# Rescheduling of the first norm product and the S5 input-weight setup over the early projection steps

A Trainium2 kernel in raw Bass, reviewed for correctness before it was run.

## The reference

~~~python
import math
import jax, jax.numpy as jnp
from jax import lax
import numpy as np
D_MODEL = 2048
BATCH = 1
SEQ = 256
DEPTH = 1
BW = D_MODEL // 4
N_BRANCH = 3
HG_HEADS = 4
HG_DIM = BW // HG_HEADS
HG_CHUNK = 16
S5_GROUP = 16
S5_GROUPS = BW // S5_GROUP
S5_STATE = 64
DT_MIN = 0.001
DT_MAX = 0.1
SB_HEADS = 4
SB_DIM = BW // SB_HEADS
SB_BLOCK = 128
D_FF = 256 * ((8 * D_MODEL // 3 + 255) // 256)
CONV_W = 3
EPS = 1e-6
IN_COLS = 8 * BW + N_BRANCH * D_MODEL
kernel_name = "hybrid_hgrn2_s5_stickbreak_block"
def rms_norm(x, g):
    xf = x.astype(jnp.float32)
    y = xf * lax.rsqrt(jnp.mean(xf * xf, axis=-1, keepdims=True) + EPS)
    return (y * g.astype(jnp.float32)).astype(x.dtype)
def hgrn2_mixer(q, f_logit, i_in, g, lb, norm_g):
    f32 = jnp.float32
    B_, L_, _ = q.shape
    nc = L_ // HG_CHUNK
    lb = lb.astype(f32)
    logf = jnp.logaddexp(jnp.log(lb), jnp.log1p(-lb) + jax.nn.log_sigmoid(f_logit.astype(f32)))
    k = -jnp.expm1(logf)
    def to_chunks(t):
        return t.astype(f32).reshape(B_, nc, HG_CHUNK, HG_HEADS, HG_DIM).transpose(1, 0, 3, 2, 4)
    qc, kc, vc, lfc = to_chunks(q), to_chunks(k), to_chunks(i_in), to_chunks(logf)
    causal = jnp.tril(jnp.ones((HG_CHUNK, HG_CHUNK), dtype=bool))
    def step(S, inp):
        qb, kb, vb, lfb = inp
        b = jnp.cumsum(lfb, axis=2)
        diff = b[:, :, :, None, :] - b[:, :, None, :, :]
        decay = jnp.exp(jnp.where(causal[:, :, None], diff, -jnp.inf))
        scores = jnp.einsum('bhtd,bhsd,bhtsd->bhts', qb, kb, decay)
        o = scores @ vb + jnp.einsum('bhtd,bhde->bhte', qb * jnp.exp(b), S)
        b_last = b[:, :, -1:, :]
        S_new = jnp.exp(b_last[:, :, 0, :, None]) * S + jnp.einsum(
            'bhsd,bhse->bhde', kb * jnp.exp(b_last - b), vb)
        return S_new, o
    S0 = jnp.zeros((B_, HG_HEADS, HG_DIM, HG_DIM), f32)
    _, o = lax.scan(step, S0, (qc, kc, vc, lfc))
    o = o.transpose(1, 0, 3, 2, 4).reshape(B_, L_, HG_HEADS, HG_DIM)
    o = o * lax.rsqrt(jnp.mean(o * o, axis=-1, keepdims=True) + EPS)
    o = o.reshape(B_, L_, BW) * norm_g.astype(f32) * jax.nn.silu(g.astype(f32))
    return o.astype(q.dtype)
def s5_mixer(u, a_re, a_im, b_re, b_im, c_re, c_im, d_skip, log_dt, w_glu):
    f32 = jnp.float32
    B_, L_, _ = u.shape
    uf = u.astype(f32)
    ug = uf.reshape(B_, L_, S5_GROUPS, S5_GROUP)
    dt = jnp.exp(log_dt.astype(f32))[:, None]
    lr, li = a_re.astype(f32), a_im.astype(f32)
    mag = jnp.exp(lr * dt)
    ab_re, ab_im = mag * jnp.cos(li * dt), mag * jnp.sin(li * dt)
    den = lr * lr + li * li
    nr, ni = ab_re - 1.0, ab_im
    z_re = (nr * lr + ni * li) / den
    z_im = (ni * lr - nr * li) / den
    br, bi = b_re.astype(f32), b_im.astype(f32)
    bb_re = z_re[..., None] * br - z_im[..., None] * bi
    bb_im = z_re[..., None] * bi + z_im[..., None] * br
    bu_re = jnp.einsum('gnc,blgc->blgn', bb_re, ug)
    bu_im = jnp.einsum('gnc,blgc->blgn', bb_im, ug)
    a_sc_re = jnp.broadcast_to(ab_re, bu_re.shape)
    a_sc_im = jnp.broadcast_to(ab_im, bu_im.shape)
    def combine(e1, e2):
        a1r, a1i, b1r, b1i = e1
        a2r, a2i, b2r, b2i = e2
        return (a2r * a1r - a2i * a1i, a2r * a1i + a2i * a1r,
                a2r * b1r - a2i * b1i + b2r, a2r * b1i + a2i * b1r + b2i)
    _, _, xs_re, xs_im = lax.associative_scan(combine, (a_sc_re, a_sc_im, bu_re, bu_im), axis=1)
    y = (jnp.einsum('gcn,blgn->blgc', c_re.astype(f32), xs_re)
         - jnp.einsum('gcn,blgn->blgc', c_im.astype(f32), xs_im))
    y = y.reshape(B_, L_, BW) + d_skip.astype(f32) * uf
    a = jax.nn.gelu(y)
    hg = a @ w_glu.astype(f32)
    out = hg[..., :BW] * jax.nn.sigmoid(hg[..., BW:])
    return out.astype(u.dtype)
def stick_breaking_mixer(q, k, v, q_g, k_g):
    f32 = jnp.float32
    B_, L_, _ = q.shape
    def heads(t):
        return t.astype(f32).reshape(B_, L_, SB_HEADS, SB_DIM).transpose(0, 2, 1, 3)
    qh = rms_norm(heads(q), q_g)
    kh = rms_norm(heads(k), k_g)
    vh = heads(v)
    nb = L_ // SB_BLOCK
    scale = SB_DIM ** -0.5
    outs = []
    for i in range(nb):
        n = i + 1
        qb = qh[:, :, i * SB_BLOCK:(i + 1) * SB_BLOCK]
        kb = kh[:, :, :n * SB_BLOCK].reshape(B_, SB_HEADS, n, SB_BLOCK, SB_DIM)
        vb = vh[:, :, :n * SB_BLOCK].reshape(B_, SB_HEADS, n, SB_BLOCK, SB_DIM)
        q_pos = i * SB_BLOCK + jnp.arange(SB_BLOCK)
        k_pos = jnp.arange(n * SB_BLOCK).reshape(n, SB_BLOCK)
        mask = k_pos[None] < q_pos[:, None, None]
        z = jnp.einsum('bhqd,bhnkd->bhqnk', qb, kb) * scale
        log_keep = jnp.where(mask, jax.nn.log_sigmoid(-z), 0.0)
        within = lax.cumsum(log_keep, axis=4, reverse=True) - log_keep
        blk_tot = jnp.sum(log_keep, axis=4)
        later = lax.cumsum(blk_tot, axis=3, reverse=True) - blk_tot
        w = jnp.where(mask, jnp.exp(jax.nn.log_sigmoid(z) + within + later[..., None]), 0.0)
        outs.append(jnp.einsum('bhqnk,bhnkd->bhqd', w, vb))
    o = jnp.concatenate(outs, axis=2)
    o = o.transpose(0, 2, 1, 3).reshape(B_, L_, BW)
    return o.astype(q.dtype)
def causal_depthwise_conv(u, w):
    return lax.conv_general_dilated(
        u, w[:, None, :].astype(u.dtype), window_strides=(1,), padding=[(CONV_W - 1, 0)],
        dimension_numbers=('NWC', 'WIO', 'NWC'), feature_group_count=u.shape[-1])
def setup_inputs(seed: int = 0) -> dict:
    key = jax.random.key(seed)
    ks = jax.random.split(key, 24)
    f32 = jnp.float32
    nrm = lambda k, shape, s: jax.random.normal(k, shape, f32) * s
    gain = lambda k, shape: 1.0 + 0.02 * jax.random.normal(k, shape, f32)
    return {
        "x": nrm(ks[0], (BATCH, SEQ, D_MODEL), 1.0),
        "w_in": nrm(ks[1], (DEPTH, D_MODEL, IN_COLS), D_MODEL ** -0.5),
        "norm_mix_g": gain(ks[2], (DEPTH, D_MODEL)),
        "hg_lb_logits": nrm(ks[3], (DEPTH, BW), 0.1),
        "hg_norm_g": gain(ks[4], (DEPTH, BW)),
        "s5_a_re": -0.5 + nrm(ks[5], (DEPTH, S5_GROUPS, S5_STATE), 0.01),
        "s5_a_im": math.pi * jnp.arange(S5_STATE, dtype=f32) + nrm(ks[6], (DEPTH, S5_GROUPS, S5_STATE), 0.01),
        "s5_b_re": nrm(ks[7], (DEPTH, S5_GROUPS, S5_STATE, S5_GROUP), (2 * S5_GROUP) ** -0.5),
        "s5_b_im": nrm(ks[8], (DEPTH, S5_GROUPS, S5_STATE, S5_GROUP), (2 * S5_GROUP) ** -0.5),
        "s5_c_re": nrm(ks[9], (DEPTH, S5_GROUPS, S5_GROUP, S5_STATE), (2 * S5_STATE) ** -0.5),
        "s5_c_im": nrm(ks[10], (DEPTH, S5_GROUPS, S5_GROUP, S5_STATE), (2 * S5_STATE) ** -0.5),
        "s5_d": nrm(ks[11], (DEPTH, BW), 1.0),
        "s5_log_dt": jax.random.uniform(ks[12], (DEPTH, S5_GROUPS), f32, math.log(DT_MIN), math.log(DT_MAX)),
        "s5_w_glu": nrm(ks[13], (DEPTH, BW, 2 * BW), BW ** -0.5),
        "sb_q_g": gain(ks[14], (DEPTH, SB_DIM)),
        "sb_k_g": gain(ks[15], (DEPTH, SB_DIM)),
        "w_branch": nrm(ks[16], (DEPTH, N_BRANCH, BW, D_MODEL), BW ** -0.5),
        "w_out": nrm(ks[17], (DEPTH, D_MODEL, D_MODEL), D_MODEL ** -0.5),
        "norm_ffn_g": gain(ks[18], (DEPTH, D_MODEL)),
        "w_up": nrm(ks[19], (DEPTH, D_MODEL, 2 * D_FF), D_MODEL ** -0.5),
        "conv_w": nrm(ks[20], (DEPTH, CONV_W, 2 * D_FF), CONV_W ** -0.5),
        "w_down": nrm(ks[21], (DEPTH, D_FF, D_MODEL), D_FF ** -0.5),
    }
def reference(x, w_in, norm_mix_g, hg_lb_logits, hg_norm_g, s5_a_re, s5_a_im, s5_b_re, s5_b_im,
              s5_c_re, s5_c_im, s5_d, s5_log_dt, s5_w_glu, sb_q_g, sb_k_g, w_branch, w_out,
              norm_ffn_g, w_up, conv_w, w_down):
    lb_all = jnp.cumsum(jax.nn.softmax(hg_lb_logits.astype(jnp.float32), axis=0), axis=0)
    lb_all = lb_all - lb_all[0:1]
    split_at = [BW * i for i in range(1, 9)]
    for l in range(DEPTH):
        h = rms_norm(x, norm_mix_g[l])
        proj = h @ w_in[l]
        hq, hf, hi, hg, su, sq, sk, sv, gates = jnp.split(proj, split_at, axis=-1)
        o_a = hgrn2_mixer(hq, hf, hi, hg, lb_all[l], hg_norm_g[l])
        o_b = s5_mixer(su, s5_a_re[l], s5_a_im[l], s5_b_re[l], s5_b_im[l], s5_c_re[l], s5_c_im[l],
                       s5_d[l], s5_log_dt[l], s5_w_glu[l])
        o_c = stick_breaking_mixer(sq, sk, sv, sb_q_g[l], sb_k_g[l])
        gate = jax.nn.sigmoid(gates)
        merged = (gate[..., :D_MODEL] * (o_a @ w_branch[l, 0])
                  + gate[..., D_MODEL:2 * D_MODEL] * (o_b @ w_branch[l, 1])
                  + gate[..., 2 * D_MODEL:] * (o_c @ w_branch[l, 2]))
        x = x + merged @ w_out[l]
        hf2 = rms_norm(x, norm_ffn_g[l])
        up = causal_depthwise_conv(hf2 @ w_up[l], conv_w[l])
        x = x + (jax.nn.silu(up[..., :D_FF]) * up[..., D_FF:]) @ w_down[l]
    return x
_drawn_inputs = setup_inputs
def setup_inputs(seed=0):
    import zlib
    import numpy as np
    out = dict(_drawn_inputs(seed))
    spreads = {}
    factors = {'norm_mix_g': 3.145,
     'hg_norm_g': 8.0,
     's5_a_re': 64.0,
     's5_a_im': 45.656,
     's5_b_re': 64.0,
     's5_b_im': 63.28,
     's5_c_re': 63.4,
     's5_c_im': 64.0,
     's5_log_dt': 46.64,
     'sb_q_g': 24.622,
     'sb_k_g': 26.676,
     'norm_ffn_g': 11.202}
    for name, (base, spread) in spreads.items():
        noise = np.random.default_rng([zlib.crc32(name.encode()), seed]).standard_normal(out[name].shape)
        drawn = base * np.exp(spread * noise) if base else spread * noise
        out[name] = __import__('jax').numpy.asarray(drawn.astype(out[name].dtype))
    for name, factor in factors.items():
        out[name] = (out[name] * factor).astype(out[name].dtype)
    return out
~~~

## The kernel before

This version passed the check below.

Parts that the change does not touch are left out, as marked.

~~~python
import math
from contextlib import ExitStack
import concourse.bass as bass
from concourse import mybir
F32 = mybir.dt.float32
F32R = mybir.dt.float32r
I32 = mybir.dt.int32
U8 = mybir.dt.uint8
ALU = mybir.AluOpType
ACT = mybir.ActivationFunctionType
P = 128
D_MODEL = 2048
SEQ = 256
BW = D_MODEL // 4
HEADS = BW // P
D_FF = 256 * ((8 * D_MODEL // 3 + 255) // 256)
KT = D_MODEL // P
FT = D_FF // P
CT = BW // P
N_BRANCH = 3
S5_GROUPS, S5_STATE, S5_CH = 32, 64, 16
ST = S5_GROUPS * S5_STATE // P
EPS = 1e-6
LEVELS = 8
HG_F, HG_Q, HG_I, HG_G, S5_U, SB_Q, SB_K, SB_V = range(8)
RING = 4
PIECE = 8
BANKS = 4
DOWN_PIECES = [PIECE] * (FT // PIECE) + [FT % PIECE]
IN_TILES = 8 * CT + N_BRANCH * KT
GLU_TILES = 2 * CT
BR_TILES = N_BRANCH * KT
OUT_TILES = KT
UP_TILES = 2 * FT
DOWN_TILES = KT
GLU_T = IN_TILES
BR_T = GLU_T + GLU_TILES
OUT_T = BR_T + BR_TILES
UP_T = OUT_T + OUT_TILES
DOWN_T = UP_T + UP_TILES
GLU_P = 2 * IN_TILES
BR_P = GLU_P + GLU_TILES // 2
OUT_P = BR_P + 2 * KT
UP_P = OUT_P + 2 * OUT_TILES
DOWN_P = UP_P + 2 * UP_TILES
assert all(x % RING == 0 for x in (GLU_P, BR_P, OUT_P, UP_P, DOWN_P, GLU_T, BR_T, OUT_T, UP_T, DOWN_T))
PRODUCTS = (["norm1", "s5_bT"] + ["lev0", "lev1", "hg_vT"] + [f"lev{k}" for k in range(2, LEVELS + 1)]
            + ["hg_o", "hg_ss", "q_ss", "k_ss", "sb_vT", "z0", "z1", "within0", "within1", "sb_o"]
            + ["bu0", "bu1", "bu2", "s5_y0", "bu3", "bu4", "s5_y1", "bu5", "bu6", "s5_y2", "bu7", "s5_y3", "norm2"])
M = {name: m for m, name in enumerate(PRODUCTS)}
AT = {"norm1": 5, "s5_bT": 7, "hg_vT": 14, "hg_o": 29, "hg_ss": 30, "q_ss": 34, "k_ss": 34, "sb_vT": 35,
      "z0": 38, "z1": 38, "within0": 41, "within1": 41, "sb_o": 44}
AT.update({f"lev{k}": 11 + 2 * k for k in range(LEVELS + 1)})
AT.update({f"bu{k}": 47 + 3 * k for k in range(8)})
AT.update({f"s5_y{c}": 54 + 6 * c for c in range(4)})
TABLE_AT = [42, 47, 54, 60]
HEAD_ORDER = [("x", 0), ("w", 0), ("x", 1), ("w", 1), ("x", 2), ("x", 3), ("w", 2), ("w", 3)]
MAGIC = 12582912.0
LN2 = math.log(2.0)
LN2_HI = 0.693359375
COARSE = 3072.0
TWO_PI = 6.283185307179586
TWO_PI_HI = 6.28125
BELOW_PI = 3.1415925
def layer(nc, xT, w_in, w_glu, w_br, w_out, w_up, w_down, norm_mix, norm_ffn, hg_gain, s5_small, s5_b, s5_c,
          s5_skip, sb_gain, conv, out):
    ctx = ExitStack()
    with ctx:
        def sb(name, shape, dt=F32, scope=None):
            return (scope or ctx).enter_context(nc.sbuf_tensor(name, shape, dt))
        raw = [sb(f"raw{s}", [P, PIECE * P]) for s in range(RING)]
        w_hi = [sb(f"w_hi{s}", [P, PIECE * P], F32R) for s in range(RING)]
        w_lo = [sb(f"w_lo{s}", [P, PIECE * P], F32R) for s in range(RING)]
        half = [sb(f"half{s}", [P, SEQ]) for s in range(2)]
        ones = sb("ones", [P, P])
        eye = sb("eye", [P, P])
        upper = sb("upper", [P, P])
        lower = sb("lower", [P, P])
        level_mask = sb("level_mask", [P, LEVELS, P], U8)
        gain_mix = sb("gain_mix", [P, KT])
        gain_ffn = sb("gain_ffn", [P, KT])
        gain_hg = sb("gain_hg", [P, HEADS])
        gain_sb = sb("gain_sb", [P, 2])
        skip_s5 = sb("skip_s5", [P, CT])
        half_pi = sb("half_pi", [P, 1])
        taps = sb("taps", [P, UP_TILES, 3])
        rstd = sb("rstd", [P, SEQ])
        var = sb("var", [P, SEQ])
        root = sb("root", [P, SEQ])
        late = ExitStack()
        act = sb("act", [P, FT, 2, SEQ], F32R, late)
        x1 = sb("x1", [P, KT, SEQ], F32, late)
        h2 = sb("h2", [P, KT, 2, SEQ], F32R, late)
# ... lines 94 to 102 left out
        s5_t = sb("s5_t", [P, 13, ST], F32, early)
        s5_bT = sb("s5_bT", [P, 2, CT, P], F32, early)
        s5_cT = sb("s5_cT", [P, 2, ST, 2, S5_CH], F32, early)
        time_f = sb("time_f", [P, SEQ], F32, early)
# ... lines 107 to 122 left out
        def group(g):
            return proj0[:, g, :, :] if g < 5 else proj1[:, g - 5, :, :]
        def proj(n):
            return group(n // CT)[:, n % CT, :] if n < 8 * CT else gates[:, n - 8 * CT, :]
        def flat(x):
            return x.rearrange("p a b -> p (a b)")
        T = [tmp[:, i, :] for i in range(7)]
        T4 = [t.rearrange("p (c t) -> p c t", c=4) for t in T]
        T2 = [tmp[:, i, :].rearrange("p (s t) -> p s t", t=P) for i in range(7)]
        bank = [ctx.enter_context(nc.psum_tensor(f"bank{b}", [P, 512], F32)) for b in range(BANKS)]
        pair = [ctx.enter_context(nc.psum_tensor(f"pair{b}", [P, 1024], F32)) for b in range(2)]
# ... lines 134 to 136 left out
        def S(name):
            if name not in sems:
                sems[name] = ctx.enter_context(nc.semaphore(name))
# ... lines 140 to 158 left out
        def _(sp):
# ... lines 160 to 163 left out
            for kind, q in HEAD_ORDER:
                if kind == "x":
                    sp.dma_start(x_first[:, 4 * q:4 * q + 4, :], xT[:, 4 * q:4 * q + 4, :]).then_inc(S(f"x_landed{q}"), 16)
                else:
                    load(q, q, w_in[q])
            with sp.Fori(1, GLU_P // RING) as i:
# ... lines 170 to 173 left out
            with sp.Fori(0, KT // 2) as i:
                for c in range(RING):
                    blocks = PIECE if c % 2 == 0 else N_BRANCH * CT - PIECE
                    load(i * RING + (BR_P + c), c, w_br[i * 2 + c // 2, :, (c % 2) * PIECE * P:(c % 2 * PIECE + blocks) * P],
                         blocks * P)
# ... lines 179 to 198 left out
        def _(pe):
# ... lines 200 to 228 left out
            def level(k):
# ... lines 230 to 234 left out
                else:
                    pe.wait_ge(S("hg_factors"), 2 * k)
                    W = T4[4 + k % 2]
# ... lines 238 to 243 left out
            def mixers(n):
# ... lines 245 to 247 left out
                if n == AT["s5_bT"]:
                    pe.wait_ge(S("s5_bb"), 4)
                    transposes("s5_bT", [T[1][:, (4 * r + c) * P:(4 * r + c + 1) * P] for r in range(2) for c in range(CT)])
                for k in range(LEVELS + 1):
# ... lines 252 to 266 left out
                for name, sem, src in (("hg_ss", None, T[1]), ("q_ss", "q_sq", T[0]), ("k_ss", "k_sq", T[1])):
                    if n == AT[name]:
                        if sem:
                            pe.wait_ge(S(sem), 1)
                        else:
                            wait_taken(pe, "hg_o")
                        fp32_product(name, [((0, P, c * 512, (c + 1) * 512), ones[:, :], src[:, c * 512:(c + 1) * 512], True, True)
                                            for c in range(2)])
# ... lines 275 to 296 left out
                if n == AT["sb_o"]:
                    pe.wait_ge(S("sb_w"), 4)
                    wait_taken(pe, "sb_vT")
                    v = group(HG_Q).rearrange("p c (b t) -> p (c b) t", b=2)
                    w = tmp[:, 0:2, :].rearrange("p a b -> p (a b)")
# ... lines 302 to 308 left out
                for k in range(8):
                    if n == AT[f"bu{k}"]:
                        if k == 0:
                            wait_taken(pe, "s5_bT")
                            pe.wait_ge(tile_scaled, CT * (S5_U + 1))
                        ops = []
                        for i in range(2):
                            for r in range(2):
                                s = 2 * k + i
                                rows = slice(32 * (s % 4), 32 * (s % 4) + 32)
                                ops.append(((0, P, (2 * i + r) * SEQ, (2 * i + r + 1) * SEQ), s5_bT[rows, r, s // 4, :],
                                            group(S5_U)[rows, s // 4, :], True, True))
                        fp32_product(f"bu{k}", ops)
                for c in range(CT):
# ... lines 323 to 338 left out
            for m in range(CT):
                for i in range(2):
                    n = GLU_T + 2 * m + i
                    bank_free(n)
                    mm = piece(n % BANKS, GLU_P + m if i == 0 else None, GLU_P + m, range(CT * i, CT * (i + 1)),
                               lambda k: glu_in[:, k, :, :], True, True)
                    mm.then_inc(piece_used if i else S("glu_first"), 1)
            pe.wait_ge(S("o_split"), 2)
            def branch_tile(i, j):
                t = 3 * j
                for b, (c, lo, src) in enumerate(((0, 0, o_hg), (0, CT, o_sb), (1, 0, o_s5))):
                    n = i * (3 * RING) + (BR_T + t + b)
                    bank_free(n)
                    if b == 2:
                        pe.wait_ge(S("o_s5_lo"), CT)
                    mm = piece((t + b) % BANKS, i * (2 * RING) + (BR_P + 2 * j + c) if b != 1 else None, 2 * j + c,
                               range(lo, lo + CT), lambda k: src[:, k, :, :], True, True)
                    mm.then_inc(S("br_first") if b == 0 else piece_used, 1)
            with pe.Fori(0, KT // RING) as i:
                for j in range(RING):
# ... lines 359 to 370 left out
            def up_body(i):
                for j in range(BANKS):
                    bank_free(i * BANKS + (UP_T + j))
                    for h in range(2):
                        mm = piece(j, i * (2 * BANKS) + (UP_P + 2 * j + h), 2 * j + h, range(PIECE),
                                   lambda k: after("h2_lo", j if isinstance(i, int) else 1, PIECE * h + k, h2), h == 0, h == 1)
                        mm.then_inc(piece_used, 1)
                    if isinstance(i, int) and j == 0:
# ... lines 379 to 396 left out
        HG_FF, HG_QQ, HG_II, HG_GG, UU, SQ, SK = (group(g) for g in (HG_F, HG_Q, HG_I, HG_G, S5_U, SB_Q, SB_K))
        Z = tmp[:, 0:2, :].rearrange("p a b -> p (a b)")[:, 0:1536]
        LOG1P = tmp[:, 2:4, :].rearrange("p a b -> p (a b)")[:, 0:1536]
        SOFTP = tmp[:, 4:6, :].rearrange("p a b -> p (a b)")[:, 0:1536]
# ... lines 401 to 405 left out
        def s5_tables(g):
            return (T4[2], T4[3]) if g % 2 == 0 else (T4[0], T4[1])
        def s5_slice(k):
            return slice(2 * (k % 2), 2 * (k % 2) + 2)
        SIDX = {n: i for i, n in enumerate(("dt", "mag", "theta", "turns", "turns_lo", "r", "cos", "sin", "t1", "t2", "t3", "zr", "zi"))}
        def s5v(name):
            return s5_t[:, SIDX[name], :]
        @block.scalar
        def _(act_e):
            def hi(i, per, p0, blocks=PIECE):
                p, s = i * per + p0, p0 % RING
                act_e.wait_ge(raw_landed[s], i * (16 * per // RING) + 16 * (p0 // RING + 1))
                if not (isinstance(p, int) and p < RING):
                    act_e.wait_ge(piece_used, p - (RING - 1))
                act_e.activation(w_hi[s][:, 0:blocks * P], raw[s][:, 0:blocks * P], ACT.Copy).then_inc(hi_ready, 1)
            def copy_half(n, j, done, value):
                act_e.wait_ge(done, value)
                if not (isinstance(n, int) and n < 2):
                    act_e.wait_ge(tile_summed, n - 1)
                act_e.activation(half[j % 2][:, :], bank[j % BANKS][:, SEQ:2 * SEQ], ACT.Copy).then_inc(half_copied, 1)
            def run(name, out_, in_, func, **kw):
                link(act_e, act_e.activation(out_, in_, func, **kw), name)
            def rough_root(name, y, v):
                act_e.wait_ge(S(name + "_var"), 1)
                run(name + "_root", y, v, ACT.Ln)
                run(name + "_root", y, y, ACT.Exp, scale=-0.5)
            def sigmoid_gates(b):
                act_e.wait_ge(tile_scaled, 8 * CT + 4 * (b + 1))
                g = flat(gates[:, 4 * b:4 * b + 4, :])
                act_e.activation(g, g, ACT.Sigmoid).then_inc(S("gate_ready"), 1)
            def mixers(n):
                if n == 4:
                    act_e.wait_ge(S("s5_r"), 1)
                    run("s5_sin", s5v("sin"), s5v("r"), ACT.Sin)
                    run("s5_absr", s5v("t2"), s5v("r"), ACT.Abs)
                    run("s5_cos", s5v("cos"), s5v("t2"), ACT.Sin, scale=-1.0, bias=half_pi[:, 0:1])
                    c_im = s5_cT[:, 1, :, :, :].rearrange("p s a c -> p (s a c)")
                    run("s5_cT_signed", c_im, c_im, ACT.Copy, scale=-1.0)
                if n == AT["norm1"] + 1:
                    rough_root("norm1", root[:, :], var[:, :])
                if n == AT["s5_bT"] + 1:
                    wait_product(act_e, "s5_bT")
                    taken(act_e.activation(s5_bT[:, :, :, :].rearrange("p r c s -> p (r c s)"), product("s5_bT")[:, :], ACT.Copy), "s5_bT")
                if n == 9:
                    act_e.wait_ge(tile_scaled, CT * (HG_F + 1))
                    f = flat(HG_FF)
                    run("hg_abs", T[0], f, ACT.Abs)
                    run("hg_exp", T[0], T[0], ACT.Exp, scale=-1.0)
                    run("hg_ln", T[0], T[0], ACT.Ln, bias=1.0)
                if n == 11:
                    act_e.wait_ge(S("hg_sp"), 1)
                    run("hg_k", T[2], T[2], ACT.Exp, scale=-1.0)
                for k in range(1, LEVELS + 1):
                    if n == AT[f"lev{k}"]:
                        if k == 1:
                            act_e.wait_ge(S("hg_lf"), 1)
                            act_e.wait_ge(S("hg_ex0"), 1)
                        else:
                            act_e.wait_ge(S("hg_segments"), 2 * (k - 1))
                        if k > 2:
                            wait_product(act_e, f"lev{k - 2}")
                        W = halves(T4[4 + k % 2], 2 ** (k - 1))
                        act_e.activation(W[1], halves(T4[1], 2 ** (k - 1))[1], ACT.Exp).then_inc(S("hg_decay"), 1)
                        act_e.activation(W[0], halves(T4[3], 2 ** (k - 1))[0], ACT.Exp).then_inc(S("hg_decay"), 1)
                if n == AT["hg_vT"] + 1:
                    wait_product(act_e, "hg_vT")
                    taken(act_e.activation(flat(HG_FF), product("hg_vT")[:, :], ACT.Copy), "hg_vT")
                if n == AT["hg_o"] + 1:
                    wait_product(act_e, "hg_o")
                    run("hg_o_out", flat(HG_II), product("hg_o")[:, :], ACT.Copy)
                    taken(act_e.activation(T[1], product("hg_o")[:, :], ACT.Square), "hg_o")
                    act_e.wait_ge(tile_scaled, CT * (HG_G + 1))
                    run("hg_sig", T[5], flat(HG_GG), ACT.Sigmoid)
                if n == AT["hg_ss"] + 1:
                    rough_root("hg", T[3], T[2])
                if n == AT["q_ss"]:
                    act_e.wait_ge(tile_scaled, CT * (SB_K + 1))
                    wait_product(act_e, "hg_ss")
                    run("q_sq", T[0], flat(SQ), ACT.Square)
                    run("k_sq", T[1], flat(SK), ACT.Square)
                if n == AT["q_ss"] + 1:
                    rough_root("q", T[3], T[2])
                if n == AT["sb_vT"] + 1:
                    rough_root("k", T[6], T[5])
                    wait_product(act_e, "sb_vT")
                    taken(act_e.activation(flat(HG_QQ), product("sb_vT")[:, :], ACT.Copy), "sb_vT")
                if n == AT["z0"] + 1:
                    for hh in range(2):
# ... lines 494 to 556 left out
            for m in range(CT):
                copy_half(GLU_T + 2 * m, 2 * m, S("glu_first"), m + 1)
                copy_half(GLU_T + 2 * m + 1, 2 * m + 1, piece_used, GLU_P + m + 1)
                hi(0, RING, BR_P + m, PIECE if m % 2 == 0 else CT)
                glu_gate(m)
                if m:
# ... lines 563 to 567 left out
            def branches(i, last):
                for j in range(RING):
                    for b in range(3):
                        if b:
                            if last and j >= 2:
                                hi(0, RING, OUT_P + 2 * (j - 2) + b - 1)
                            else:
                                hi(i, 2 * RING, BR_P + 2 * (j + 2) + b - 1, PIECE if b == 1 else CT)
                        n = i * (3 * RING) + (BR_T + 3 * j + b)
                        done, value = ((S("br_first"), i * RING + (j + 1)) if b == 0 else
                                       (piece_used, i * (2 * RING) + (BR_P + 2 * j + b)))
                        copy_half(n, 3 * j + b, done, value)
# ... lines 580 to 586 left out
            def outs(i, last):
                for j in range(BANKS):
                    for c in range(2):
                        if last and j >= 2:
                            hi(0, RING, UP_P + 2 * (j - 2) + c)
                        else:
                            hi(i, 2 * BANKS, OUT_P + 2 * (j + 2) + c)
                    copy_half(i * BANKS + (OUT_T + j), j, piece_used, i * (2 * BANKS) + (OUT_P + 2 * j + 2))
# ... lines 595 to 600 left out
            def tap2(t, j):
                act_e.wait_ge(S("up_scaled"), t + 1)
                if not (isinstance(t, int) and t < 4):
                    act_e.wait_ge(S("act_lo"), (t - 2) // 2 if isinstance(t, int) else conv_base(t, j))
                act_e.activation(convd[:, j % 4, :], padded[:, j % 2, 2:], ACT.Copy, scale=taps[:, t, 2:3]).then_inc(S("tap2"), 1)
            def ups(i, last):
                for j in range(BANKS):
# ... lines 608 to 613 left out
                    for c in range(2):
                        if last and j >= 2:
                            hi(0, RING, DOWN_P + 2 * (j - 2) + c)
                        else:
                            hi(i, 2 * BANKS, UP_P + 2 * (j + 2) + c)
                    if first and j == 1:
# ... lines 620 to 642 left out
            def downs(i, last):
                n_p = len(DOWN_PIECES)
                for j in range(BANKS):
                    for c in range(n_p):
                        p = j * n_p + RING + c
                        if not last or p < BANKS * n_p:
                            hi(i, BANKS * n_p, DOWN_P + p, DOWN_PIECES[p % n_p])
                    copy_half(i * BANKS + (DOWN_T + j), j, piece_used, i * (BANKS * n_p) + (DOWN_P + n_p * (j + 1)))
# ... lines 651 to 654 left out
        def _(ve):
            def lo(i, per, p0, blocks=PIECE):
                p, s = i * per + p0, p0 % RING
                ve.wait_ge(hi_ready, p + 1)
                w = slice(0, blocks * P)
                ve.tensor_tensor(w_lo[s][:, w], raw[s][:, w], w_hi[s][:, w].bitcast(F32), ALU.subtract).then_inc(lo_ready, 1)
            def add_halves(n, j, dest):
                ve.wait_ge(half_copied, n + 1)
                ve.tensor_tensor(dest, bank[j % BANKS][:, 0:SEQ], half[j % 2][:, :], ALU.add).then_inc(tile_summed, 1)
            def tt(name, out_, a, b, op):
                link(ve, ve.tensor_tensor(out_, a, b, op), name)
            def ts(name, out_, a, s1, s2, op0, op1=None):
                ins = ve.tensor_scalar(out_, a, s1, None, op0) if op1 is None else ve.tensor_scalar(out_, a, s1, s2, op0, op1)
                link(ve, ins, name)
            def stt(name, out_, a, s_, b, op0, op1):
                link(ve, ve.scalar_tensor_tensor(out_, a, s_, b, op0, op1), name)
            def inverse_root(name, v, y, t):
                ve.wait_ge(S(name + "_root"), 2)
# ... lines 673 to 675 left out
            def token_norm(name):
# ... lines 677 to 679 left out
                stt(name + "_rstd", rstd[:, :], rstd[:, :], 1.5, root[:, :], ALU.add, ALU.mult)
            def mean(name, out_, of):
                wait_product(ve, name)
                n_feat = D_MODEL if name.startswith("norm") else P
                taken(ve.tensor_scalar(out_, product(name)[:, 0:of], 1.0 / n_feat, EPS, ALU.mult, ALU.add), name)
                wait_taken(ve, name)
            def exact_exp(out_, x):
                c, n_, r, p = "s5_setup", s5v("t1"), s5v("t2"), s5v("t3")
                ts(c, n_, x, 1.0 / LN2, MAGIC, ALU.mult, ALU.add)
                ts(c, n_, n_, MAGIC, None, ALU.subtract)
                stt(c, r, n_, -LN2_HI, x, ALU.mult, ALU.add)
                stt(c, r, n_, -(LN2 - LN2_HI), r, ALU.mult, ALU.add)
# ... lines 692 to 695 left out
                ts(c, n_, n_, -126.0, 127.0, ALU.max, ALU.min)
                ts(c, bits, n_, 127.0, None, ALU.add)
                ts(c, bits, bits, 23, None, ALU.logical_shift_left)
                stt(c, out_, p, 1.0, s5v("r"), ALU.add, ALU.mult)
            def s5_decay(part):
                if part == 0:
                    ve.wait_ge(S("s5_landed"), 16 * 11)
                    exact_exp(s5v("dt"), s5_in[:, 2, :])
                    tt("s5_setup", s5v("zr"), s5_in[:, 0, :], s5v("dt"), ALU.mult)
                else:
                    exact_exp(s5v("mag"), s5v("zr"))
            def s5_angle():
                c, li = "s5_setup", s5_in[:, 1, :]
                tt(c, s5v("theta"), li, s5v("dt"), ALU.mult)
                ts(c, s5v("t3"), s5v("theta"), 1.0 / TWO_PI, MAGIC, ALU.mult, ALU.add)
                ts(c, s5v("t3"), s5v("t3"), MAGIC, None, ALU.subtract)
                stt(c, s5v("theta"), s5v("t3"), -TWO_PI_HI, s5v("theta"), ALU.mult, ALU.add)
                stt(c, s5v("theta"), s5v("t3"), -(TWO_PI - TWO_PI_HI), s5v("theta"), ALU.mult, ALU.add)
                ts(c, s5v("turns"), s5v("theta"), 1.0 / TWO_PI, None, ALU.mult)
                ts(c, s5v("turns_lo"), s5v("turns"), COARSE, COARSE, ALU.add, ALU.subtract)
                tt(c, s5v("t3"), s5v("turns"), s5v("turns_lo"), ALU.subtract)
                ts(c, s5v("turns"), s5v("turns_lo"), 0.0, None, ALU.add)
                ts(c, s5v("turns_lo"), s5v("t3"), 0.0, None, ALU.add)
                ts("s5_r", s5v("r"), s5v("theta"), BELOW_PI, -BELOW_PI, ALU.min, ALU.max)
            def s5_input_gain():
                c, lr, li = "s5_setup", s5_in[:, 0, :], s5_in[:, 1, :]
                ve.wait_ge(S("s5_cos"), 1)
                tt(c, s5v("cos"), s5v("cos"), s5v("mag"), ALU.mult)
                ts(c, s5v("cos"), s5v("cos"), 1.0, None, ALU.subtract)
                tt(c, s5v("sin"), s5v("sin"), s5v("mag"), ALU.mult)
                tt(c, s5v("t1"), lr, lr, ALU.mult)
                tt(c, s5v("t2"), li, li, ALU.mult)
                tt(c, s5v("t1"), s5v("t1"), s5v("t2"), ALU.add)
                link(ve, ve.reciprocal(s5v("t3"), s5v("t1")), c)
                tt(c, s5v("t1"), s5v("cos"), lr, ALU.mult)
                tt(c, s5v("t2"), s5v("sin"), li, ALU.mult)
                tt(c, s5v("t1"), s5v("t1"), s5v("t2"), ALU.add)
                tt(c, s5v("zr"), s5v("t1"), s5v("t3"), ALU.mult)
                tt(c, s5v("t1"), s5v("sin"), lr, ALU.mult)
                tt(c, s5v("t2"), s5v("cos"), li, ALU.mult)
                tt(c, s5v("t1"), s5v("t1"), s5v("t2"), ALU.subtract)
                tt(c, s5v("zi"), s5v("t1"), s5v("t3"), ALU.mult)
            def s5_input_weights():
                c = "s5_setup"
                b = T[0].rearrange("p (r s c) -> p r s c", r=4, c=S5_CH)
                full = [P, ST, S5_CH]
                zr, zi = (bc(s5v(x).unsqueeze(2), full) for x in ("zr", "zi"))
                out_ = T[1].rearrange("p (r s g c) -> p r s g c", r=2, s=ST, g=2)
                for r, (x, y, op) in enumerate(((0, 1, ALU.subtract), (1, 0, ALU.add))):
                    tt(c, b[:, 2], b[:, x], zr, ALU.mult)
                    tt(c, b[:, 3], b[:, y], zi, ALU.mult)
                    for g in range(2):
                        rows = slice(64 * g, 64 * g + 64)
                        tt("s5_bb", out_[rows, r, :, g, :], b[rows, 2], b[rows, 3], op)
            def masks():
                ve.wait_ge(S("iota"), 3)
                diff, xor = T[4][:, 0:P].bitcast(I32), T[4][:, P:2 * P].bitcast(I32)
                row = T[4][:, 2 * P:3 * P].bitcast(I32)
                link(ve, ve.memset(half_pi[:, :], TWO_PI / 4), "masks")
                link(ve, ve.tensor_tensor(xor, xor, row, ALU.bitwise_xor), "masks")
                ts("masks", eye[:, :], diff, 0.0, None, ALU.is_equal)
                ts("masks", upper[:, :], diff, 0.0, None, ALU.is_gt)
                ts("masks", lower[:, :], diff, 0.0, None, ALU.is_lt)
                for k in range(1, LEVELS):
                    stt("masks", level_mask[:, k, :], xor, float(2 ** (k - 1)), upper[:, :], ALU.is_ge, ALU.mult)
            def mixers(n):
                if n == 1:
                    masks()
                if n == 2 or n == 3:
                    s5_decay(n - 2)
                if n == 4:
                    s5_angle()
                if n == 5:
                    s5_input_gain()
                if n == 6:
                    s5_input_weights()
                if n == AT["norm1"] + 1:
                    mean("norm1", var[:, :], SEQ)
                    ve.nop().then_inc(S("norm1_var"), 1)
                    token_norm("norm1")
                if n == 10:
                    ve.wait_ge(S("hg_ln"), 1)
                    f = flat(HG_FF)
                    stt("hg_sp", T[2], f, 0.0, T[0], ALU.max, ALU.add)
                    stt("hg_lf", T[1], f, 0.0, T[0], ALU.min, ALU.subtract)
                    link(ve, ve.memset(T[3], 0.0), "hg_ex0")
                for k in range(1, LEVELS + 1):
                    if n == AT[f"lev{k}"]:
                        W = halves(T4[4 + k % 2], 2 ** (k - 1))
                        ve.wait_ge(S("hg_decay"), 2 * k)
                        ve.tensor_tensor(W[1], W[1], halves(HG_QQ, 2 ** (k - 1))[1], ALU.mult).then_inc(S("hg_factors"), 1)
                        ve.tensor_tensor(W[0], W[0], halves(T4[2], 2 ** (k - 1))[0], ALU.mult).then_inc(S("hg_factors"), 1)
                full = [P, 8, P]
                for k in range(LEVELS + 1):
                    if n == AT[f"lev{k}"] + 1:
                        wait_product(ve, f"lev{k}")
                        ps = product(f"lev{k}").rearrange("p (s t) -> p s t", t=P)
                        if k == 0:
                            ins = ve.tensor_tensor(T2[6], ps, bc(eye[:, :].unsqueeze(1), full), ALU.mult)
                        elif k < LEVELS:
                            ins = ve.copy_predicated(T2[6], bc(level_mask[:, k:k + 1, :], full), ps)
                        else:
                            ins = ve.tensor_copy(T[0][:, 0:512], product("lev8")[:, 0:512])
                        taken(ins, f"lev{k}")
                        wait_taken(ve, f"lev{k}")
                if n == AT["hg_ss"] + 1:
                    mean("hg_ss", T[2], 1024)
                    ve.nop().then_inc(S("hg_var"), 1)
                if n == AT["hg_ss"] + 2:
                    inverse_root("hg", T[2], T[3], T[4])
                if n == AT["hg_ss"] + 3:
                    ve.wait_ge(S("hg_sig"), 1)
                    tt("hg_norm", flat(HG_GG), flat(HG_GG), T[5], ALU.mult)
                    tt("hg_norm", flat(HG_II), flat(HG_II), T[3], ALU.mult)
                    for c in range(HEADS):
                        stt("hg_out", HG_GG[:, c, :], HG_II[:, c, :], gain_hg[:, c:c + 1], HG_GG[:, c, :], ALU.mult, ALU.mult)
                if n == AT["q_ss"] + 1:
                    mean("q_ss", T[2], 1024)
                    ve.nop().then_inc(S("q_var"), 1)
                    mean("k_ss", T[5], 1024)
                    ve.nop().then_inc(S("k_var"), 1)
                if n == AT["q_ss"] + 2:
                    inverse_root("q", T[2], T[3], T[4])
                    ts("sb_gain", gain_sb[:, 0:1], gain_sb[:, 0:1], P ** -0.5, None, ALU.mult)
                    stt("q_normed", flat(SQ), flat(SQ), gain_sb[:, 0:1], T[3], ALU.mult, ALU.mult)
                if n == AT["q_ss"] + 3:
                    inverse_root("k", T[5], T[6], T[4])
                    stt("k_normed", flat(SK), flat(SK), gain_sb[:, 1:2], T[6], ALU.mult, ALU.mult)
# ... lines 824 to 828 left out
                if n == AT["z0"] + 2:
                    ve.wait_ge(S("sb_ln"), 1)
                    stt("sb_sp", SOFTP, Z, 0.0, LOG1P, ALU.max, ALU.add)
                    stt("sb_ls", Z, Z, 0.0, LOG1P, ALU.min, ALU.subtract)
                    causal("sb_masked", SOFTP)
                if n == AT["within0"] + 1:
                    for hh in range(2):
                        wait_product(ve, f"within{hh}")
                        z = Z[:, 768 * hh:768 * (hh + 1)]
                        taken(ve.tensor_tensor(z, z, product(f"within{hh}")[:, 0:768], ALU.subtract), f"within{hh}")
                if n == AT["within0"] + 2:
                    ve.wait_ge(S("sb_wexp"), 1)
                    causal("sb_w", Z)
                for g in range(4):
                    if n == TABLE_AT[g] + 2:
                        ve.wait_ge(S("s5_phase"), 3 * (g + 1))
                        cos, sin = s5_tables(g)
                        for i in range(4):
                            s_ = 4 * g + i
                            stt("s5_phase2", cos[:, i, :], time_f[:, :], s5v("turns_lo")[:, s_:s_ + 1], cos[:, i, :], ALU.mult, ALU.add)
                        ts("s5_phase2", flat(sin), flat(cos), MAGIC, MAGIC, ALU.add, ALU.subtract)
                        tt("s5_phase2", flat(cos), flat(cos), flat(sin), ALU.subtract)
                for k in range(8):
                    if n == AT[f"bu{k}"] + 1:
# ... lines 853 to 865 left out
                        tt("s5_rot", y_re, y_re, t0, ALU.add)
                        tt("s5_rot", y_im, y_im, t1, ALU.subtract)
                        for y in (y_re, y_im):
                            for i in range(2):
# ... lines 870 to 887 left out
                if n == 76:
                    ve.wait_ge(S("glu_in_hi"), 1)
                    tt("glu_in_lo", glu_in[:, :, 1, :], UU, glu_in[:, :, 0, :].bitcast(F32), ALU.subtract)
                if n == 78:
                    for m, (o, x) in enumerate(((o_hg, HG_GG), (o_sb, HG_II))):
                        ve.wait_ge(S("o_hi"), m + 1)
                        tt("o_split", o[:, :, 1, :], x, o[:, :, 0, :].bitcast(F32), ALU.subtract)
            for kind, k in HEAD_ORDER:
                if kind == "w":
                    lo(0, RING, k)
                    continue
                for c in range(4 * k, 4 * k + 4):
                    ve.wait_ge(S("a_in_hi"), c + 1)
                    ve.scalar_tensor_tensor(a_in[:, c, 1, :], x_first[:, c, :], gain_mix[:, c:c + 1], a_in[:, c, 0, :].bitcast(F32),
                                            ALU.mult, ALU.subtract).then_inc(S("a_in_lo"), 1)
            for n in range(IN_TILES):
                for p in (2 * n + 4, 2 * n + 5):
# ... lines 905 to 907 left out
            def glu_split(m):
                ve.wait_ge(S("o_s5_hi"), m + 1)
                ve.tensor_tensor(o_s5[:, m, 1, :], HG_FF[:, m, :], o_s5[:, m, 0, :].bitcast(F32), ALU.subtract)\
                    .then_inc(S("o_s5_lo"), 1)
            for m in range(CT):
                add_halves(GLU_T + 2 * m, 2 * m, HG_FF[:, m, :])
                add_halves(GLU_T + 2 * m + 1, 2 * m + 1, HG_QQ[:, m, :])
                lo(0, RING, BR_P + m, PIECE if m % 2 == 0 else CT)
                ve.wait_ge(S("glu_sig"), m + 1)
                tt("glu_out", HG_FF[:, m, :], HG_FF[:, m, :], HG_QQ[:, m, :], ALU.mult)
# ... lines 918 to 943 left out
            def outs(i, last):
                for j in range(BANKS):
# ... lines 946 to 956 left out
                    ve.scalar_tensor_tensor(h2[:, t, 1, :], x1[:, t, :], gain_ffn[:, bass.ds(t, 1)], h2[:, t, 0, :].bitcast(F32),
                                            ALU.mult, ALU.subtract).then_inc(S("h2_lo"), 1)
            with ve.Fori(0, OUT_TILES // BANKS - 1) as i:
                outs(i, False)
# ... lines 961 to 1023 left out
        def _(pool):
            def tt(name, out_, a, b, op):
                link(pool, pool.tensor_tensor(out_, a, b, op), name)
            b = T[0].rearrange("p (r x) -> p r x", r=4)
# ... lines 1028 to 1136 left out
def kernel(**inputs):
# ... lines 1138 to 1179 left out
    for name, v in arrays.items():
        arrays[name] = v = np.ascontiguousarray(v)
        args.append(nc.dram_tensor(name, v.shape, mybir.dt.from_np(v.dtype), kind="ExternalInput").ap())
    args.append(nc.dram_tensor("out", (KT // BANKS, P, BANKS, SEQ), F32, kind="ExternalOutput").ap())
# ... lines 1184 to 1188 left out
~~~

## The change

The S5 discretised input weights took one long Vector step. The change computes the real half at step 6 and the imaginary half at step 7, so weight splitting and tile sums are held up less between them. The `norm1` and `s5_bT` products each move one step later, `s5_bT` to keep its distance from the Vector work it depends on. Explicit waits are added where the HGRN2 stage takes over the scratch rows T[0] and T[1].

~~~diff
--- before.py
+++ after.py
@@ -47,9 +47,9 @@
 PRODUCTS = (["norm1", "s5_bT"] + ["lev0", "lev1", "hg_vT"] + [f"lev{k}" for k in range(2, LEVELS + 1)]
             + ["hg_o", "hg_ss", "q_ss", "k_ss", "sb_vT", "z0", "z1", "within0", "within1", "sb_o"]
             + ["bu0", "bu1", "bu2", "s5_y0", "bu3", "bu4", "s5_y1", "bu5", "bu6", "s5_y2", "bu7", "s5_y3", "norm2"])
 M = {name: m for m, name in enumerate(PRODUCTS)}
-AT = {"norm1": 5, "s5_bT": 7, "hg_vT": 14, "hg_o": 29, "hg_ss": 30, "q_ss": 34, "k_ss": 34, "sb_vT": 35,
+AT = {"norm1": 6, "s5_bT": 8, "hg_vT": 14, "hg_o": 29, "hg_ss": 30, "q_ss": 34, "k_ss": 34, "sb_vT": 35,
       "z0": 38, "z1": 38, "within0": 41, "within1": 41, "sb_o": 44}
 AT.update({f"lev{k}": 11 + 2 * k for k in range(LEVELS + 1)})
 AT.update({f"bu{k}": 47 + 3 * k for k in range(8)})
 AT.update({f"s5_y{c}": 54 + 6 * c for c in range(4)})
@@ -446,8 +446,9 @@
                 if n == AT["s5_bT"] + 1:
                     wait_product(act_e, "s5_bT")
                     taken(act_e.activation(s5_bT[:, :, :, :].rearrange("p r c s -> p (r c s)"), product("s5_bT")[:, :], ACT.Copy), "s5_bT")
                 if n == 9:
+                    act_e.wait_ge(S("s5_bb"), 4)
                     act_e.wait_ge(tile_scaled, CT * (HG_F + 1))
                     f = flat(HG_FF)
                     run("hg_abs", T[0], f, ACT.Abs)
                     run("hg_exp", T[0], T[0], ACT.Exp, scale=-1.0)
@@ -734,20 +735,19 @@
                 tt(c, s5v("t1"), s5v("sin"), lr, ALU.mult)
                 tt(c, s5v("t2"), s5v("cos"), li, ALU.mult)
                 tt(c, s5v("t1"), s5v("t1"), s5v("t2"), ALU.subtract)
                 tt(c, s5v("zi"), s5v("t1"), s5v("t3"), ALU.mult)
-            def s5_input_weights():
+            def s5_input_weights(r):
                 c = "s5_setup"
                 b = T[0].rearrange("p (r s c) -> p r s c", r=4, c=S5_CH)
                 full = [P, ST, S5_CH]
                 zr, zi = (bc(s5v(x).unsqueeze(2), full) for x in ("zr", "zi"))
                 out_ = T[1].rearrange("p (r s g c) -> p r s g c", r=2, s=ST, g=2)
-                for r, (x, y, op) in enumerate(((0, 1, ALU.subtract), (1, 0, ALU.add))):
-                    tt(c, b[:, 2], b[:, x], zr, ALU.mult)
-                    tt(c, b[:, 3], b[:, y], zi, ALU.mult)
-                    for g in range(2):
-                        rows = slice(64 * g, 64 * g + 64)
-                        tt("s5_bb", out_[rows, r, :, g, :], b[rows, 2], b[rows, 3], op)
+                tt(c, b[:, 2], b[:, r], zr, ALU.mult)
+                tt(c, b[:, 3], b[:, 1 - r], zi, ALU.mult)
+                for g in range(2):
+                    rows = slice(64 * g, 64 * g + 64)
+                    tt("s5_bb", out_[rows, r, :, g, :], b[rows, 2], b[rows, 3], ALU.add if r else ALU.subtract)
             def masks():
                 ve.wait_ge(S("iota"), 3)
                 diff, xor = T[4][:, 0:P].bitcast(I32), T[4][:, P:2 * P].bitcast(I32)
                 row = T[4][:, 2 * P:3 * P].bitcast(I32)
@@ -766,16 +766,17 @@
                 if n == 4:
                     s5_angle()
                 if n == 5:
                     s5_input_gain()
-                if n == 6:
-                    s5_input_weights()
+                if n == 6 or n == 7:
+                    s5_input_weights(n - 6)
                 if n == AT["norm1"] + 1:
                     mean("norm1", var[:, :], SEQ)
                     ve.nop().then_inc(S("norm1_var"), 1)
                     token_norm("norm1")
                 if n == 10:
                     ve.wait_ge(S("hg_ln"), 1)
+                    wait_product(ve, "s5_bT")
                     f = flat(HG_FF)
                     stt("hg_sp", T[2], f, 0.0, T[0], ALU.max, ALU.add)
                     stt("hg_lf", T[1], f, 0.0, T[0], ALU.min, ALU.subtract)
                     link(ve, ve.memset(T[3], 0.0), "hg_ex0")
~~~

## The check

The check is the build for the chip, then a run in the instruction-level simulator with its race detector on. The run must end, and the outputs must be finite and agree with the reference within bounds. The ways it can end:

A. it passes
B. a data race: two accesses to the same memory (SBUF, PSUM or DRAM) that nothing orders, a PSUM bank conflict among them
C. a semaphore race: a wait that different increments can meet, or an increment or clear that is not ordered with a wait and can change what the wait sees
D. deadlock or hang: instructions wait on each other for ever, whether the build finds the cycle, the simulator stops, or the run times out
E. NaN or inf turns up in an output or on the way
F. wrong values: finite, but they differ from the reference by more than the check allows
G. a read of memory that was never written or still holds another tile's data, or an access out of bounds
H. the build refuses the kernel: no space, an operand or instruction that the hardware rules do not allow, or a check of the builder such as low-precision accumulation
I. the chip stops the program with an error

## The review, before the run

**Arithmetic of the split.** The old loop used `(0, 1, subtract)` and then `(1, 0, add)`. The new body takes `b[:, r]` with `zr`, `b[:, 1 - r]` with `zi`, and `ALU.add if r else ALU.subtract`. For r=0 that is b0·zr − b1·zi, and for r=1 it is b1·zr + b0·zi, so both are unchanged. The output slice `out_[rows, r, :, g, :]` is also the same. T[0] views as 4·16·16 = 1024 and T[1] as 2·16·2·16 = 1024.

**Inputs that must survive from step 6 to step 7.** `b[:, 0]` and `b[:, 1]` are only read. `zr` and `zi` are last written in `s5_input_gain` at step 5. Between the halves the Vector engine runs `lo` and `add_halves`, neither of which names T[0] or s5_t. Scratch `b[:, 2]` and `b[:, 3]` is rewritten by the same engine. Each op goes through `link`, whose body is not shown but served the same sequence before.

**`s5_bb` count.** There are two increments per call and two calls, so 4 in total, all from the Vector engine. PE waits `pe.wait_ge(S("s5_bb"), 4)` at step 8, and the last increments come at Vector step 7. Before, the pair was 7 and 6, so the lag of one step is kept.

**T[0] handover.** ACT writes T[0] with `hg_abs` at n == 9. The branch `n == AT["s5_bT"] + 1` is now also 9 and stands earlier in `mixers`. `wait_product(act_e, "s5_bT")` therefore precedes `hg_abs`, and that product required `s5_bb` = 4. The added `act_e.wait_ge(S("s5_bb"), 4)` says the same directly.

**T[1] handover.** The s5_bT transposes read T[1]. The Vector engine overwrites it with `hg_lf` at n == 10, after `hg_ln` and now after `wait_product(ve, "s5_bT")`. Both orders hold.

**Product order and PSUM pairs.** `PRODUCTS` begins norm1, s5_bT, lev0, lev1. The PE steps are 6, 8, 11, 13, so issue order still matches the indices. If the taken count is shared between engines, its order survives. ACT waits for `norm1_var` at step 7, which follows the Vector's `taken` and `wait_taken` for norm1. ACT takes s5_bT only at step 9.

**Deadlock, step by step.**
- At Vector step 7, `mean("norm1")` needs PE step 6.
- ACT step 7 `rough_root` needs `norm1_var` from Vector step 7. The Vector engine then needs ACT's two roots.
- If ACT converts pieces 16 and 17 and copies tile 6's half before its step 7 mixers, as the surrounding schedule implies, there is no cycle.
- `hi` for piece 19 needs `piece_used` 16, which tiles 0 to 7 supply before PE blocks in step 8's mixers.
- PE step 8 waits on Vector step 7, whose norm1 work needs only PE step 6.
- ACT step 9 waits for `tile_scaled` 4. That needs the reciprocal root from Vector step 7, which depends on ACT's step 7 roots and on nothing of ACT step 9.
- Vector step 10 waits for PE step 8 and ACT step 9, and neither depends on Vector step 10.

**Later consumers.** The `bu` products still use `wait_taken(pe, "s5_bT")`. lev0 at step 11 follows both moved products. `root`, `var` and `rstd` see the same order of writers.

**Operand rules.** The half-partition ops read `b[rows, 2]` and `b[rows, 3]` from the same start partition. This avoids the two-quadrant input hazard that the Trainium skill's "VectorE: DVE Perf Modes" page describes. Dtypes and allocations are unchanged.

**Least trusted place.** The storage of norm1's squared input is not shown. `s5_input_weights(0)` can run while norm1 at PE step 6 is still reading. This matters only if the squares sit in T[1], in the scratch half of T[0], or in projection tile 6. T[0] already holds the S5 B weights and T[1] is reserved for their products. The gate and later projection tiles are idle this early, so such an alias is unlikely. Pool code that names a literal step is the other unseen risk, but its visible dependencies are semaphore waits.

Chances: A 0.87, B 0.05, C 0.02, D 0.03, E 0.005, F 0.015, G 0.005, H 0.004, I 0.001.

Forecast: A

## The result

The version passed the check.

## An earlier try

An earlier version of this change failed with a data race:

~~~text
RaceCondition: Single-core race (core 0)
WRITE(tmp) without proper synchronization with prior op READ(tmp) which is DVE instruction #124, but this WRITE is only synchronized with DVE instructions through #120.
Prior Instruction I-6922 : DVE TensorTensor out=[dt.float32@tmp_set+512:[[7168, 128], [1, 256]]] in=[dt.float32@tmp_set+256:[[7168, 128], [1, 256]], dt.float32@s5_t_set+176:[[208, 128], [1, 16], [0, 16]]] op=AluOpType.mult  update:S[s5_setup]++1
Current Instruction I-4810 : ACT Activation wait:S[tile_scaled]>=4 out=[dt.float32@tmp_set:[[7168, 128], [1, 1024]]] in=[dt.float32@proj0_set:[[5120, 128], [1, 1024]], 0, 1, 0] func=ActivationFunctionType.Abs  update:S[hg_abs]++1
~~~

From that version to this one:

~~~diff
--- before.py
+++ after.py
@@ -42,19 +42,19 @@
 BR_P = GLU_P + GLU_TILES // 2
 OUT_P = BR_P + 2 * KT
 UP_P = OUT_P + 2 * OUT_TILES
 DOWN_P = UP_P + 2 * UP_TILES
 assert all(x % RING == 0 for x in (GLU_P, BR_P, OUT_P, UP_P, DOWN_P, GLU_T, BR_T, OUT_T, UP_T, DOWN_T))
 PRODUCTS = (["norm1", "s5_bT"] + ["lev0", "lev1", "hg_vT"] + [f"lev{k}" for k in range(2, LEVELS + 1)]
             + ["hg_o", "hg_ss", "q_ss", "k_ss", "sb_vT", "z0", "z1", "within0", "within1", "sb_o"]
             + ["bu0", "bu1", "bu2", "s5_y0", "bu3", "bu4", "s5_y1", "bu5", "bu6", "s5_y2", "bu7", "s5_y3", "norm2"])
 M = {name: m for m, name in enumerate(PRODUCTS)}
-AT = {"norm1": 6, "s5_bT": 9, "hg_vT": 14, "hg_o": 29, "hg_ss": 30, "q_ss": 34, "k_ss": 34, "sb_vT": 35,
+AT = {"norm1": 6, "s5_bT": 8, "hg_vT": 14, "hg_o": 29, "hg_ss": 30, "q_ss": 34, "k_ss": 34, "sb_vT": 35,
       "z0": 38, "z1": 38, "within0": 41, "within1": 41, "sb_o": 44}
 AT.update({f"lev{k}": 11 + 2 * k for k in range(LEVELS + 1)})
 AT.update({f"bu{k}": 47 + 3 * k for k in range(8)})
 AT.update({f"s5_y{c}": 54 + 6 * c for c in range(4)})
 TABLE_AT = [42, 47, 54, 60]
 HEAD_ORDER = [("x", 0), ("w", 0), ("x", 1), ("w", 1), ("x", 2), ("x", 3), ("w", 2), ("w", 3)]
 MAGIC = 12582912.0
 LN2 = math.log(2.0)
 LN2_HI = 0.693359375
@@ -441,18 +441,19 @@
                     run("s5_cos", s5v("cos"), s5v("t2"), ACT.Sin, scale=-1.0, bias=half_pi[:, 0:1])
                     c_im = s5_cT[:, 1, :, :, :].rearrange("p s a c -> p (s a c)")
                     run("s5_cT_signed", c_im, c_im, ACT.Copy, scale=-1.0)
                 if n == AT["norm1"] + 1:
                     rough_root("norm1", root[:, :], var[:, :])
                 if n == AT["s5_bT"] + 1:
                     wait_product(act_e, "s5_bT")
                     taken(act_e.activation(s5_bT[:, :, :, :].rearrange("p r c s -> p (r c s)"), product("s5_bT")[:, :], ACT.Copy), "s5_bT")
                 if n == 9:
+                    act_e.wait_ge(S("s5_bb"), 4)
                     act_e.wait_ge(tile_scaled, CT * (HG_F + 1))
                     f = flat(HG_FF)
                     run("hg_abs", T[0], f, ACT.Abs)
                     run("hg_exp", T[0], T[0], ACT.Exp, scale=-1.0)
                     run("hg_ln", T[0], T[0], ACT.Ln, bias=1.0)
                 if n == 11:
                     act_e.wait_ge(S("hg_sp"), 1)
                     run("hg_k", T[2], T[2], ACT.Exp, scale=-1.0)
                 for k in range(1, LEVELS + 1):
@@ -760,26 +761,27 @@
             def mixers(n):
                 if n == 1:
                     masks()
                 if n == 2 or n == 3:
                     s5_decay(n - 2)
                 if n == 4:
                     s5_angle()
                 if n == 5:
                     s5_input_gain()
-                if n == 7 or n == 8:
-                    s5_input_weights(n - 7)
+                if n == 6 or n == 7:
+                    s5_input_weights(n - 6)
                 if n == AT["norm1"] + 1:
                     mean("norm1", var[:, :], SEQ)
                     ve.nop().then_inc(S("norm1_var"), 1)
                     token_norm("norm1")
                 if n == 10:
                     ve.wait_ge(S("hg_ln"), 1)
+                    wait_product(ve, "s5_bT")
                     f = flat(HG_FF)
                     stt("hg_sp", T[2], f, 0.0, T[0], ALU.max, ALU.add)
                     stt("hg_lf", T[1], f, 0.0, T[0], ALU.min, ALU.subtract)
                     link(ve, ve.memset(T[3], 0.0), "hg_ex0")
                 for k in range(1, LEVELS + 1):
                     if n == AT[f"lev{k}"]:
                         W = halves(T4[4 + k % 2], 2 ** (k - 1))
                         ve.wait_ge(S("hg_decay"), 2 * k)
                         ve.tensor_tensor(W[1], W[1], halves(HG_QQ, 2 ** (k - 1))[1], ALU.mult).then_inc(S("hg_factors"), 1)
~~~

## Which parts matter

Each of these was run through the same check:

- the change without its part at lines 51 to 51 (from `AT = {"norm1": 5, "s5_bT": 7, "hg_vT": 14, "hg_o": 29, "hg_ss": 30, "q`) of the kernel before: passed the check
- the change without its part at lines 450 to 450 (from `act_e.wait_ge(tile_scaled, CT * (HG_F + 1))`) of the kernel before: passed the check
- the change without its part at lines 778 to 778 (from `f = flat(HG_FF)`) of the kernel before: passed the check

## Why

The change moves who uses `T[0]` and `T[1]` when. The result is a pass, and the earlier try shows where the margin was.

**T[0] from Vector to ACT.** `s5_input_weights` keeps the S5 weights and its scratch in `T[0]`. At n == 9 ACT overwrites that row with `run("hg_abs", T[0], f, ACT.Abs)`.

In the passing version `AT["s5_bT"] + 1` is 9, and that branch stands before `if n == 9:` in ACT's `mixers`. ACT therefore executes `wait_product(act_e, "s5_bT")` first. PE issues that product only after `pe.wait_ge(S("s5_bb"), 4)`. The count of 4 is two increments from each of two calls, so the last Vector use of `T[0]` comes before `hg_abs`. The added `act_e.wait_ge(S("s5_bb"), 4)` states the same order. The run without it passed, so the product wait already carries it.

**How the earlier try broke.** There the weights ran at steps 7 and 8 and `s5_bT` was 9, so ACT took the product at step 10, after `hg_abs`. The only wait on `hg_abs` was `wait:S[tile_scaled]>=4`.

The report names the Vector side as `out=tmp_set+512`, `in=tmp_set+256` and `s5_t_set+176`. With 256 elements per row of `b` and 16 per entry of `s5_t`, that is `b[:, 2] = b[:, 1] * zr`, with `zr` at index 11. It is the first operation of the r = 1 call, which ran at step 8. ACT was ordered only behind DVE #120, and this operation is #124.

**T[1] from PE to Vector.** The transposes read `T[1]`, and the Vector engine overwrites it at n == 10 with `hg_lf`. It first waits for `hg_ln`. ACT increments that only after its own wait on the `s5_bT` product, so `hg_ln` carries PE's read as well. The run without the part that adds `wait_product(ve, "s5_bT")` passed, which agrees.

In the earlier try `hg_ln` came before ACT's wait on that product, so `hg_ln` did not carry PE's read there; whether another wait, such as the one behind the tile sums, did is not shown. The tool stopped at `T[0]`, and no run shows a race on `T[1]`.

**Step numbers in `AT`.** The run with `norm1` at 5 and `s5_bT` at 7 passed with the split weights. The product is then taken at step 8, still before `hg_abs`, and PE's step 7 waits for the Vector engine's step 7 without a cycle. The later step numbers are thus not needed for correctness.

**Values.** For r = 0 the code gives b0·zr − b1·zi, and for r = 1 it gives b1·zr + b0·zi, as the loop did. In the code shown, `zr`, `zi` and the first two rows of `b` are only read between the halves. Exchanging the operations would give wrong values (not run).

**What stays open.** Removing both added waits together was not run. The code says it should hold, since ACT's wait on the product before `hg_abs` carries both orders. The earlier try with only the `s5_bb` wait added was not run either, so the runs do not isolate which part of the repair would have sufficed. The bodies of `wait_product`, `taken` and `link` are left out, and their role is read from their use.

## On a chip

The pass gives no time on a chip, so whether the split shortens the stall is open; nothing shown measures it. The Trainium skill's "VectorE: DVE Perf Modes" page says a Vector operation can read stale data from the one before it unless something separates them; here that rests on `link`, whose body is left out.

## The review in hindsight

The review was right, and the deciding step was the T[0] handover: the branch `n == AT["s5_bT"] + 1` is "now also 9 and stands earlier in `mixers`", so ACT's wait on the product precedes `hg_abs`. The earlier try failed exactly where that branch came after `hg_abs`. The review also said that the added `s5_bb` wait "says the same directly", and the run without it passed.

The T[1] paragraph is thinner. It says "Both orders hold" without working out that `hg_ln` alone already carries PE's read, because ACT waits for the product before it issues `hg_abs`. The run without the Vector wait passed, which agrees.

The place it trusted least, an alias of norm1's squares with T[0], T[1] or tile 6, was left as unlikely, since their storage is not shown. The pass with `norm1` at 6 showed no such conflict.

## What to carry to other kernels

When a step is moved in a schedule where engines share scratch rows, list the next writer of each row and find the wait that puts it after the last reader or writer on every other engine. That wait may be an indirect one, such as an engine's take of a product that happens to stand earlier in its code, and moving the take by one step can remove it: here 8 passed and 9, with the weights one step later and no explicit wait, raced. An explicit wait on the real producer's count keeps the order from depending on step numbers, even where a run without it passes; that the wait can be met without a cycle still has to be checked.
